# A change to a kernel

A Trainium2 kernel in raw Bass. Each change is traced through the code before it is run; then its result is given, and at the end why.

## The inputs

From the reference program:

~~~python
D_MODEL = 1024
BATCH = 1
SEQ = 128
DEPTH = 2
DEC_BATCH = 1
DEC_SEQ = 128
PAST_LEN = 128
GRID_W = 64
MA_HEADS = 4
MA_DK = 128
MA_DV = 128
MA_CHUNK = 64
NA_HEADS = 8
NA_DH = 64
NA_KR_MAX = 8
NA_KC = 16
NA_QB = 16
NA_KB = NA_QB + NA_KC
CTX_QBLOCK = 128
HG_HEADS = 4
HG_DK = 128
HG_DV = 128
HG_CHUNK = 32
BRANCH_W = 512
MA_W = MA_HEADS * MA_DK
NA_W = NA_HEADS * NA_DH
HG_W = HG_HEADS * HG_DK
N_GROUPS = 4
EXP_PER_GROUP = 4
N_EXPERTS = N_GROUPS * EXP_PER_GROUP
TOP_K_INNER = 2
D_EXPERT = 512
ROPE_BASE = 10000.0
LN_EPS = 1e-5
RMS_EPS = 1e-6
DEEPNORM_ALPHA = (2 * DEPTH) ** 0.25
DEEPNORM_BETA = (8 * DEPTH) ** -0.25
IN_SIZES = (MA_W, MA_W, MA_HEADS * MA_DV, MA_HEADS * MA_DV,
            MA_HEADS, MA_HEADS, MA_HEADS, MA_HEADS,
            NA_W, NA_W, NA_W,
            HG_W, HG_W, HG_W, HG_HEADS * HG_DV, HG_HEADS * HG_DV,
            D_MODEL, D_MODEL, D_MODEL)
N_IN = sum(IN_SIZES)
kernel_name = "hybrid_mlstm_natten_hgrn2_hmoe_diffusion_step"
~~~

The reference program's inputs, by name, type and shape:

~~~text
x_prompt: float32 [1, 128, 1024]
x_sample: float32 [1, 128, 1024]
c: float32 [1, 1024]
cache_na_k: float32 [1, 2, 8, 128, 64]
cache_na_v: float32 [1, 2, 8, 128, 64]
state_mlstm_C: float32 [1, 2, 2, 4, 128, 128]
state_mlstm_n: float32 [1, 2, 2, 4, 128]
state_mlstm_m: float32 [1, 2, 2, 4]
state_hgrn: float32 [1, 2, 2, 4, 128, 128]
c_ctx: float32 [1024]
w_mod: float32 [2, 1024, 6144]
b_mod: float32 [2, 6144]
w_in: float32 [2, 1024, 9232]
b_in: float32 [2, 9232]
mlstm_fbias: float32 [2, 2, 4]
hgrn_lb_logits: float32 [2, 2, 512]
na_rpb: float32 [2, 8, 15, 31]
w_branch: float32 [2, 3, 512, 1024]
w_out: float32 [2, 1024, 1024]
ln_g: float32 [2, 2, 1024]
ln_b: float32 [2, 2, 1024]
w_rg: float32 [2, 1024, 4]
w_re: float32 [2, 1024, 16]
w_e1: float32 [2, 16, 1024, 512]
w_e3: float32 [2, 16, 1024, 512]
w_e2: float32 [2, 16, 512, 1024]
~~~

## The kernel

This version passes the check below. Parts that the changes do not touch are left out, as marked.

~~~python
from contextlib import ExitStack
import numpy as np
import concourse.bass as bass
from concourse import mybir
F32 = mybir.dt.float32
BF16 = mybir.dt.bfloat16
U8 = mybir.dt.uint8
I32 = mybir.dt.int32
ALU = mybir.AluOpType
ACT = mybir.ActivationFunctionType
X = mybir.AxisListType.X
P = 128
# ... lines 13 to 19 left out
NAH, NAD = 8, 64
BT = W // P
NE = 16
FE = 512
GRID_W = 64
NEG = -1.0e30
# ... lines 26 to 29 left out
NSCALE = NAD ** -0.5
RING = 3
# ... lines 32 to 41 left out
assert N_IN % RING == 0
CI, CF_F, CF_B, CQ, AQ, AK, AV, AO, BQ, BK, BV, CG = range(12)
BY_FEATURE = (CF_F, CF_B, CQ, BQ, BK)
CHUNK_COL = [5136, 3600, 4112, 4624, 0, 512, 1024, 1536, 2064, 2576, 3088, 5648] + [6160 + W * j for j in range(6)]
GATES_COL = 2048
GATE_BUF = [CF_F, CF_B, CQ, CI, AQ, AK]
# ... lines 48 to 60 left out
def ring_order(l):
# ... lines 62 to 67 left out
    return [("none", l, i) for i in range(-len(order) % RING)] + order
RING_ORDER = [ring_order(l) for l in range(DEPTH)]
AT = [{item: i for i, item in enumerate(order)} for order in RING_ORDER]
# ... lines 71 to 73 left out
assert all(n % RING == 0 for n in FIRST_EXPERT)
EXPERT_LOADS = [NE // 2 - 2, NE // 2 - 1, NE // 2]
EVEN_IN_RING = [0, 0, 1]
LOADED = [[sum(n // RING + EXPERT_LOADS[r] for n in FIRST_EXPERT[:l]) for r in range(RING)] for l in range(DEPTH)]
# ... lines 78 to 97 left out
assert HEAD_LDATA == SLOT
# ... lines 99 to 114 left out
def ready_quarter(chunk, g):
    return 4 * chunk + (4 if chunk in BY_FEATURE else 2 * g + 2)
# ... lines 117 to 123 left out
        q += 1 + SPARE.get(r[:2], SPARE.get(r[0], 0))
    return at
def h_needs(r):
    kind, g, _ = r
    return {"prep": [(CQ, g)], "out": [(CI, g)], "gate": [(CG, g)]}.get(kind, [])
def t_needs(r):
    kind, g, _ = r
# ... lines 131 to 142 stand in the diff
READ = {"C11 first": 1, "C11": 2, "C12 first": 3, "C22 first": 4, "C12 second": 5, "C22": 6, "C12": 7}
SUM = {"T1": 1, "T2": 2, "T3": 3, "T4": 4}
HALF = W // 2
BR_ORDER = ["A11 B11", "A12 B21", "S2 T2", "S1 T1", "S3 T3", "S4 B22", "A22 T4"]
BR_DONE = {"A11 B11": 1, "A12 B21": 2, "S2 T2": 3, "S1 T1": 4, "S3 T3": 5, "A22 T4": 6}
BR_SUMS_DVE = [(0, "T1"), (0, "T2"), (1, "T1"), (1, "T2")]
BR_SUMS_POOL = [(0, "T3"), (0, "T4"), (1, "T3"), (1, "T4"), (2, "T1"), (2, "T2"), (2, "T3"), (2, "T4")]
BR_SUM_AT = [{"T1": 0, "T3": 2, "T2": 1, "T4": 3}, {"T1": 4, "T2": 5, "T3": 1, "T4": 0}, {"T1": 2, "T2": 3, "T3": 5, "T4": 4}]
BR_SUM_AFTER = {(1, "T3"): (0, "S2 T2"), (1, "T4"): (0, "S1 T1"), (2, "T1"): (0, "S3 T3"), (2, "T2"): (0, "A22 T4"),
                (2, "T3"): (1, "S2 T2"), (2, "T4"): (1, "S1 T1")}
# ... lines 153 to 159 left out
assert max(H_AT + T_AT) < TURN_AT and T_AT[0] <= LB_AT and ROTATE_AT >= ready_quarter(AK, 1) and LB_AT + 4 < H_AT[H_ROUNDS.index(("silu", 0, 0))]
assert A_SUMS_AT > max(H_AT)
FIRST_DECAY = T_ROUNDS.index(("decay", 0, 0))
assert T_AT[FIRST_DECAY] + 1 < T_AT[FIRST_DECAY + 1]
assert HEAD_AT <= min(H_AT[H_ROUNDS.index(("out", 1, 0))], *(T_AT[T_ROUNDS.index(r)] for r in (("inter", 1, 0), ("na_cache", 1, 0), ("na_scores", 1, 0))))
assert all(ready_quarter(12 + j, 0) - 1 > (H_AT[-3] if j < 4 else T_AT[T_ROUNDS.index(("gate", 1, 0))]) for j in range(6))
def build(nc, dram, out):
    ctx = ExitStack()
    with ctx:
        def sb(name, shape, dt=F32):
            return ctx.enter_context(nc.sbuf_tensor(name, shape, dt))
        def sem(name):
            return ctx.enter_context(nc.semaphore(name))
        ring = sb("ring", [P, RING, SLOT])
        bias_ring = sb("bias_ring", [P, RING, W])
# ... lines 175 to 179 left out
        ch = sb("ch", [P, G, 12, W])
# ... lines 181 to 205 left out
        a_sum = dict(zip(("S1", "S2", "S3", "S4"), (hbuf[:, i * W:(i + 1) * W].rearrange("p (k t) -> p k t", k=4) for i in range(4))))
        b_sum = dict(zip(("T1", "T2", "T3", "T4"), (hbuf[:, (4 + 2 * i) * W:(6 + 2 * i) * W].rearrange("p (k n) -> p k n", k=4) for i in range(4))))
        early_a_sum = dict(zip(("S1", "S2", "S3", "S4"), (spare[:, i, :].rearrange("p (k t) -> p k t", k=4) for i in range(4))))
# ... lines 209 to 214 left out
        dg = tbuf[:, 2 * W:4 * W].rearrange("p (d n) -> p d n", d=2)
        am = tbuf[:, 4 * W:5 * W]
        qTa = tbuf[:, 5 * W:6 * W]
        kTa = tbuf[:, 6 * W:7 * W]
        hs = tbuf[:, 7 * W:8 * W]
        na_s, na_pT, na_cT, na_k_back = em, dg, am, hs
        na_o = [qTa, kTa]
# ... lines 222 to 227 stand in the diff
        br_b_place = [ch[:, g, c:c + 2, :] for g, c in ((0, BQ), (0, BV), (0, AV), (1, AV), (1, BQ), (1, BV))]
        br_b_sum = [{t: br_b_place[at] for t, at in places.items()} for places in BR_SUM_AT]
        y_part = hbuf[:, 4 * W:8 * W].rearrange("p (g n) -> p g n", g=G)
        gated = hbuf[:, 8 * W:10 * W]
        h2tok = chf[:, 4 * W:8 * W].rearrange("p (g n) -> p g n", g=G)
        xgT = tbuf[:, 0:2 * W].rearrange("p (k s) -> p k s", k=KT)
        esig = tbuf[:, 2 * W:2 * W + FE // 2]
# ... lines 235 to 245 left out
        second_up = [values[:, :, :, :].rearrange("p g h n -> p (g h n)")[:, 0:2 * W], bias_ring[:, 0:2, :].rearrange("p r n -> p (r n)"),
# ... lines 247 to 312 left out
        psum = ctx.enter_context(nc.psum_tensor("psum", [P, 8, W], F32))
        PJ, EX, PP, T = 0, 2, 4, 6
        BRANCH = {b: [ch[:, g, c, :] for g in range(G)] for b, c in ((0, AO), (2, CG))}
        ON_CHAIN, ON_4, ON_5 = ("A11 B11", "S2 T2", "S3 T3", "A22 T4"), ("A12 B21", "S4 B22"), ("S1 T1",)
# ... lines 317 to 326 left out
        def bank(b, n=1):
# ... lines 328 to 338 left out
        def widen(engine, arrays, half, side):
            v = qk[:, arrays, :].rearrange("p d (m s n) -> p d m s n", s=2, n=half)[:, :, :, side, :]
            other = totals(half).rearrange("p d (m s) -> p d m s", s=2)[:, :, :, 1 - side]
            return engine.tensor_tensor(v, v, other.unsqueeze(3).to_broadcast([P, 2, W // (2 * half), half]), ALU.mult)
        def na_scores(a):
            return psum[:, T:T + 2, a * (W // 2):(a + 1) * (W // 2)].rearrange("p b (j n) -> p b j n", j=2)
        def over_heads(ap):
            return ap.unsqueeze(1).to_broadcast([P, HEADS, P])
        def over_cols(ap, n=P):
            return ap.unsqueeze(2).to_broadcast([P, 4, n])
# ... lines 349 to 355 left out
        ones = c_("ones").to_broadcast([P, P])
# ... lines 357 to 384 left out
        slot_loaded = [sem(f"slot_loaded{i}") for i in range(RING)]
        first_half_loaded = sem("first_half_loaded")
        next_half_loaded = sem("next_half_loaded")
        bias_loaded = [sem(f"bias_loaded{i}") for i in range(RING)]
# ... lines 389 to 409 left out
        proj_read = sem("proj_read")
        a_summed = sem("a_summed")
        b_summed = sem("b_summed")
        product_filled, product_read = sem("product_filled"), sem("product_read")
# ... lines 414 to 473 left out
        class Chain:
# ... lines 475 to 482 left out
            def close(self):
                assert self.n <= self.per, (self.s, self.n)
                if self.n < self.per:
                    self.eng.sem_inc(self.s, self.per - self.n)
        def proj(l, c, g):
            return l * (2 * N_IN) + (2 * RING + 2 * c + g + 1)
# ... lines 489 to 521 left out
        def br_b_block(l, b, name):
# ... lines 523 to 525 left out
            w = ring[:, AT[l]["branch", l, b] % RING, :].rearrange("p (k n) -> p k n", k=BT)
            return w[:, 2 * i:2 * i + 2, j * W:(j + 1) * W]
        def product_bank(c, p):
            if c not in LATE:
                return EARLY_CHAIN[c] if p in ON_CHAIN else EX if p in ON_4 else EX + 1
            return PJ + (c + 1) % 2 if p in ON_CHAIN else 4 if p in ON_4 else 5
        def a_block(name, sums=a_sum):
            if name in sums:
                return sums[name]
            i, j = int(name[1]) - 1, int(name[2]) - 1
# ... lines 536 to 542 stand in the diff
        def chunk_arrived(eng, l, c):
            i = AT[l]["in", l, c]
            eng.wait_ge(slot_loaded[i % RING], arrived(l, i))
        def sigmoid_at(q):
            if q % 2 == 0 or q < 4 * 12:
                return []
            n = (q - 4 * 12) // 2
# ... lines 550 to 556 left out
        def used(l, i):
            return BASE[l] + (RING + i + 1)
        def used_e(l, e, i, j):
            at = 0 if isinstance(e, int) and (e, i, j) == (0, 0, 0) else ((-1, 1, 4), (2, 3, 5 if isinstance(e, int) and e == NE - 2 else 6))[i][j]
            return e * 3 + (BASE[l] + RING + FIRST_EXPERT[l] + at + 1)
        def ring_e(l, j):
            return j
        def arrived_e(l, e, j):
            first_odd = LOADED[l][j] + FIRST_EXPERT[l] // RING + EVEN_IN_RING[j]
            return e * 8 + (first_odd * 16 - 8)
        def first_down_arrived(l):
            return (LOADED[l][2] + FIRST_EXPERT[l] // RING + 1) * 16
# ... lines 569 to 596 left out
        def arrived(l, i):
            return (LOADED[l][i % RING] + i // RING + 1) * 16
# ... lines 599 to 628 left out
        T_CHUNK = {(kind, g): (c, 1 if c in BY_FEATURE else g) for g in range(G)
                   for kind, c in (("turn", AK), ("read_f", AV), ("na_back", BK), ("na_scores", BK), ("na_out", BV))}
        block = ctx.enter_context(nc.Block())
        @block.sync
        def _(sp):
            def load(l, i):
                kind, item_l, n = RING_ORDER[l][i]
                j = i % RING
# ... lines 637 to 646 left out
            def gates(l, sub):
                r = mod_row(GATE[sub], 0, 0)
                sp.wait_ge(rows_stored, l * 16 + 16 + (16 if (l, sub) == (1, 1) else 0))
                sp.dma_start(gate_b[sub].rearrange("p a n -> p (a n)"),
                             row_mem[l, r * W:(r + 2 * G) * W].unsqueeze(0).to_broadcast([P, 2 * G * W])).then_inc(ln_loaded, 16)
# ... lines 652 to 659 left out
            def first_chunk(l, i):
                j = i % RING
# ... lines 662 to 664 left out
                if l == 0:
                    sp.wait_ge(slot_used, BASE[l] + (i + 2))
                    sp.dma_start(ring[:, (i + 1) % RING, 0:SLOT // 2], dram["stream"][stream_slot("in", l, 1), :, 0:SLOT // 2]).then_inc(next_half_loaded, 16)
# ... lines 668 to 670 left out
            def second_chunk_end(i):
                j = i % RING
# ... lines 673 to 681 left out
            for l in range(DEPTH):
                for i, (kind, _, c) in enumerate(RING_ORDER[l]):
# ... lines 684 to 689 left out
                    if kind == "in":
                        sp.wait_ge(proj_read, l * (2 * N_IN) + (2 * c + 2))
                        if c in BY_FEATURE:
                            sp.dma_start(bias_ring[:, c % RING, 0:HEADS], dram["b_in"][l * N_IN + c, 0].rearrange("(h p) -> p h", p=P), allow_slow_non_contiguous=True)\
                              .then_inc(bias_loaded[c % RING], 16)
                        else:
                            if c == 0 and l:
                                sp.wait_ge(layer_mods_filled, l)
                            sp.dma_start(bias_ring[:, c % RING, :], dram["b_in"][l * N_IN + c]).then_inc(bias_loaded[c % RING], 16)
# ... lines 699 to 707 left out
                    if (kind, c) == ("branch", 2):
                        sp.wait_ge(product_filled, filled(l, LATE[-1], "A22 T4"))
# ... lines 710 to 723 left out
                sp.wait_ge(br_filled, br_done(l, 1, "A22 T4"))
# ... lines 725 to 728 left out
                sp.wait_ge(br_filled, br_done(l, 2, "A22 T4"))
# ... lines 730 to 803 left out
        def _(pe):
            pe.sem_inc(slot_used, RING)
# ... lines 806 to 831 left out
            def layer_mod(j):
                pe.wait_ge(layer_mods_loaded[j], 16 * (1 if j else len(second_up)))
                by_tile = lambda v: [v[:, at:at + W] for at in range(0, v.shape[-1], W)]
# ... lines 835 to 842 left out
            def early_columns(part):
                pe.wait_ge(rows_added, part + 1)
# ... lines 845 to 866 left out
            for l in range(DEPTH):
                def h_round(n):
# ... lines 869 to 881 left out
                    if kind == "out":
                        pe.wait_ge(proj_read, proj(l, CI, g))
                        if g == 0:
                            for d in range(2):
                                for h in range(HEADS):
                                    hp = slice(h * P, (h + 1) * P)
                                    pe.matmul(psum[:, EX + d, hp], k_tok[:, d, hp], ch[:, g, CI, hp], start=True, stop=True)
                        for h in range(HEADS):
                            hp = slice(h * P, (h + 1) * P)
                            mm = pe.matmul(psum[:, PP, hp], att[:, hp], ch[:, g, CI, hp], start=True, stop=(g == 0))
# ... lines 892 to 895 left out
                def t_round(n):
# ... lines 897 to 910 left out
                    if kind in ("max", "decay"):
                        v = ig if kind == "max" else mx
                        for d in range(2):
                            for h, hp in enumerate(tiles):
                                mm = pe.transpose(psum[:, T + d, hp], v[:, d, g, h:h + 1].to_broadcast([P, P]), ident)
                    if kind == "turn":
                        if g == 1:
                            pe.wait_ge(rotated, l + 1)
                        turn(T, ch[:, g, AQ, :])
                        mm = turn(T + 1, ch[:, g, AK, :])
# ... lines 921 to 923 left out
                    if kind in ("read_f", "read_b"):
                        d = 0 if kind == "read_f" else 1
                        if (d, g) == (0, 1):
                            for h, hp in enumerate(tiles):
                                pe.matmul(psum[:, T + 1, 304 + 2 * h:306 + 2 * h], qTa[:, hp], l_("n0")[:, h::HEADS], start=True, stop=True)
                        for h, hp in enumerate(tiles):
                            mm = pe.matmul(psum[:, T + h // 2, (h % 2) * (P + 1):(h % 2 + 1) * (P + 1)], em[:, d, hp], values[:, g, h, :],
                                           start=True, stop=True)
                    if kind == "inter":
                        for d in range(2):
                            for h, hp in enumerate(tiles):
                                mm = pe.matmul(psum[:, T + d, hp], qTa[:, hp], C0[:, d, h, :], start=True, stop=True)
                    if kind == "state":
                        for h, hp in enumerate(tiles):
# ... lines 938 to 941 left out
                    if kind == "na_back":
                        mm = turn(T, ch[:, 0, BK, :])
                    if kind == "na_cache":
                        mm = turn(T, l_("ck"))
                    if kind == "na_scores":
                        for a in range(1 + g):
                            for j, jp in enumerate(tiles[2 * i:2 * i + 2]):
                                for o in (0, NAD):
                                    keys = na_cT[o:o + NAD, jp] if a else ch[o:o + NAD, g, BK, jp]
                                    mm = pe.matmul(na_scores(a)[:, o // NAD, j, :], ch[o:o + NAD, g, BQ, jp], keys, start=True, stop=True)
# ... lines 952 to 955 left out
                    if kind == "na_out":
                        for j in range(2):
                            for a in range(1 + g):
                                for o in range(2):
                                    head, jp = 4 * i + 2 * j + o, tiles[2 * o + j]
                                    v = (l_("cv") if a else ch[:, g, BV, :])[:, head * NAD:(head + 1) * NAD]
# ... lines 962 to 992 left out
                def before_first_chunk(q):
                    g, part = q // 2, q % 2
                    if l == 0:
                        if part == 0:
# ... lines 997 to 1007 left out
                    elif part == 0:
# ... lines 1009 to 1020 left out
                def product(c, p):
                    early = c not in LATE
                    first = c == (EARLY[l] if early else LATE)[0]
                    before = c if first else c - 1
                    if p == "A11 B11":
                        slot(l, "in", l, c)
                        if early:
# ... lines 1028 to 1030 left out
                    if p == "A12 B21":
                        if not first:
                            pe.wait_ge(product_read, evacuated(l, before, "C12"))
                        elif early:
                            pe.wait_ge(proj_read, proj(l, c - 1, 0))
                    if p == "S2 T2":
                        pe.wait_ge(a_summed, 2 * l + (1 if early else 2))
                        pe.wait_ge(b_summed, summed(l, c, "T2"))
                        pe.wait_ge(product_read, evacuated(l, c, "C11 first"))
                    if p == "S1 T1":
                        if first and not early:
# ... lines 1042 to 1044 left out
                    if p == "S3 T3":
                        pe.wait_ge(b_summed, summed(l, c, "T3"))
                        pe.wait_ge(product_read, evacuated(l, c, "C12 first"))
                    if p == "S4 B22":
                        pe.wait_ge(b_summed, summed(l, c, "T4"))
                        pe.wait_ge(product_read, evacuated(l, c, "C11"))
                    if p == "A22 T4":
# ... lines 1052 to 1065 stand in the diff
                    lm, m = MODS_AFTER[l][c]
                    w = slot(l, "mod", lm, m)
                    pe.wait_ge(rows_added, added(lm, m) - 1)
                    mod_products(w, m, FAST_MODS if c in LATE else MODS, True, True).then_inc(slot_used, 1)
                for q in ([0, 2, 1, 3] if l == 0 else [0, 1, 2, 3]) + list(range(4, QUARTERS)):
                    c, g, part = q // 4, (q // 2) % 2, q % 2
                    if c == 0:
# ... lines 1073 to 1095 left out
                    if (c, part) == (0, 0):
                        pe.wait_ge(first_half_loaded, l * 16 + 16)
                        w = ring[:, AT[l]["in", l, c] % RING, :].rearrange("p (k n) -> p k n", k=KT)
                    else:
                        w = slot(l, "in", l, c)
                    if part == 0 and c:
                        pe.wait_ge(proj_read, proj(l, c - 1, g))
                    if c in BY_FEATURE:
                        b, half_done = PROJ_BANK.get((l, c), (PJ, PJ + 1))[g], (l, c) in PROJ_BANK
                        for k in range(KT // 2 if half_done else 0, KT):
                            mm = pe.matmul(psum[:, b, part * G * P:(part + 1) * G * P], w[:, k, (2 * g + part) * P:(2 * g + part + 1) * P],
                                           hT[:, k, :], start=(k == 0), stop=(k == KT - 1), skip_group_check=half_done)
                    else:
                        for k in range(4 * part, 4 * part + 4):
# ... lines 1110 to 1112 left out
                    if part:
# ... lines 1114 to 1122 left out
                def branch_product(b, p):
                    if p == "A11 B11":
# ... lines 1125 to 1131 left out
                    if p == "A12 B21" and b:
                        pe.wait_ge(*((proj_read, proj(l, N_IN - 1, 1)) if b == 1 else (mod_ready, l + 2)))
                    if p == "S2 T2":
                        pe.wait_ge(br_a_summed, l * N_BR + max(BR_A_SUMS[b], 2))
                        pe.wait_ge(*br_sums(l, b, "T2"))
                        pe.wait_ge(br_copied, br_copies(l, b, "C11"))
                    if p == "S3 T3":
                        pe.wait_ge(*br_sums(l, b, "T3"))
                        pe.wait_ge(br_copied, br_copies(l, b, "C12"))
                    if p == "S4 B22":
                        pe.wait_ge(*br_sums(l, b, "T4"))
                        pe.wait_ge(br_read, br_reads(l, b, "C11"))
                    if p == "A22 T4":
# ... lines 1145 to 1151 left out
                    mm.then_inc(slot_used if p == "S4 B22" else br_filled, 1)
                for b in range(N_BR):
                    for p in BR_ORDER:
                        if (b, p) == (2, "A22 T4"):
                            turn_y(0, 0, "C11")
                        branch_product(b, p)
                def out_half(hf, part):
                    w = slot(l, "out", l, hf)
                    for k in range(KT // 2 * part, KT // 2 * (part + 1)):
# ... lines 1161 to 1178 left out
                def route(g, tile_by_tile=False):
                    for n, k in enumerate((0, 1, 4, 2, 5, 3, 6, 7)):
# ... lines 1181 to 1226 left out
                def gather_split(n, part, first=False):
# ... lines 1228 to 1238 left out
                def gather(n, part, at):
                    pe.wait_ge(pick_ready, n + 2)
                    pe.wait_ge(xg_ready, n + part if at == XG else n)
# ... lines 1242 to 1246 left out
                by_tile = lambda v: [v[:, at:at + FE] for at in range(0, v.shape[-1], FE)]
# ... lines 1248 to 1416 left out
        def _(act):
# ... lines 1418 to 1432 left out
            for l in range(DEPTH):
# ... lines 1434 to 1436 left out
                def h_round(n):
# ... lines 1438 to 1447 left out
                    elif kind == "silu":
                        act.wait_ge(h_forget, l * G + (g + 1))
                        act.activation(qk[:, K_F::3, :], f_T, ACT.Copy, scale=-1.0, bias=1.0).then_inc(h_act, 1)
# ... lines 1451 to 1468 left out
                    elif kind == "gate":
                        act.wait_ge(proj_read, proj(l, CG, g))
                        s = hbuf[:, 0:W]
                        act.activation(s, ch[:, g, CG, :], ACT.Exp, scale=-1.0).then_inc(h_exp, 1)
# ... lines 1473 to 1475 left out
                def t_round(n):
# ... lines 1477 to 1511 left out
                    elif kind == "gate":
# ... lines 1513 to 1515 left out
                        act.activation(am, ch[:, g, AO, :], ACT.Exp, scale=-1.0).then_inc(t_back, 1)
# ... lines 1517 to 1526 left out
                    elif kind == "na_scores":
                        act.wait_ge(t_half, half(l, n))
                        for a in range(1 + g):
                            for j in range(4):
                                jp = slice(j * P, (j + 1) * P)
                                from_psum = a == 1 or g == 0
                                ins = act.activation(na_s[:, a, jp], na_scores(a)[:, j // 2, j % 2, :] if from_psum else na_s[:, a, jp], ACT.Exp,
                                                     bias=n_mb[:, j:j + 1], scale=NSCALE if from_psum else 1.0,
                                                     accum_out=n_sum[:, a, j:j + 1])
                        ins.then_inc(t_act, 1)
                    elif kind == "na_probs":
# ... lines 1538 to 1540 left out
                        act.activation(na_share.rearrange("p (j o n) -> p j o n", j=2, o=2),
                                       n_sum[:, 0, :].rearrange("p (o j) -> p j o", o=2).unsqueeze(3).to_broadcast([P, 2, 2, NAD]), ACT.Copy)                           .then_inc(t_act, 1)
# ... lines 1543 to 1551 left out
                def sigmoid_head(c, g):
# ... lines 1553 to 1555 left out
                    act.activation(sig, ch[:, g, GATE_BUF[c - 12], :], ACT.Exp, scale=-1.0).then_inc(sig_exp, 1)
# ... lines 1557 to 1568 left out
                for q in range(QUARTERS):
# ... lines 1570 to 1584 left out
                    if q == 4 * BV + 3:
                        act.wait_ge(proj_read, proj(l, c, 0))
                        act.dma_start(out["na_v"][l].rearrange("h t n -> t h n"),
                                      ch[:, 0, c, :].rearrange("p (h n) -> p h n", h=NAH)).then_inc(kv_stored, 16)
# ... lines 1589 to 1705 left out
        def _(dve):
# ... lines 1707 to 1709 left out
            dve.sem_inc(proj_read, 2 * RING)
# ... lines 1711 to 1723 left out
            for l in range(DEPTH):
# ... lines 1725 to 1747 left out
                if l == 0:
                    dve.wait_ge(b_rows_loaded, DEPTH * 16)
                    for part in range(2):
                        dve.wait_ge(early_filled, part + 1)
                        if part:
                            dve.wait_ge(rows_added, part)
                        tt(rows[:, 0, :], rows[:, 0, :], bank(T), ALU.add).then_inc(rows_added, 1)
                        dve.wait_ge(cols_filled, part + 1)
# ... lines 1756 to 1765 left out
                def h_round(n):
# ... lines 1767 to 1772 left out
                    elif kind == "silu":
# ... lines 1774 to 1777 left out
                        link(stt(out=f_T, in0=h_sig, scalar=TINY, in1=h_tmp, op0=ALU.max, op1=ALU.subtract), h_forget)
                        link(tt(q_T, ch[:, g, CQ, :], hsig[:, 2 * W:3 * W], ALU.mult))
# ... lines 1780 to 1798 left out
                    elif kind == "gate":
# ... lines 1800 to 1803 left out
                        link(tt(s, s, ch[:, g, CG, :], ALU.mult))
                        tt(ch[:, g, CG, :], s, o_norm[:, g, :], ALU.mult).then_inc(h_dve, 1)
                def t_round(n):
                    kind, g, i = T_ROUNDS[n]
                    dve.wait_ge(t_pe, l * NT + (n + 1))
                    if kind == "forget":
# ... lines 1810 to 1812 left out
                        for d in range(2):
                            tt(ig[:, d, :, :], z[:, d, :, 0, :], b[:, d, 0, :].unsqueeze(1).to_broadcast([P, G, 4]), ALU.add)
                            link(tt(fz[:, d, :, :], z[:, d, :, 1, :], b[:, d, 1, :].unsqueeze(1).to_broadcast([P, G, 4]), ALU.add))
                            link(tt(fz[:, d, :, :], fz[:, d, :, :], fb[:, d, :].unsqueeze(1).to_broadcast([P, G, 4]), ALU.add))
# ... lines 1817 to 1822 left out
                        tt(lf, fz, fn, ALU.subtract).then_inc(t_dve, 1)
                    elif kind == "cumsum":
                        flat = [v.rearrange("p d g h -> p (d g h)") for v in (bc, ig)]
                        link(dve.tensor_copy(flat[0], psum[:, T, 0:16]))
                        tt(flat[1], flat[1], flat[0], ALU.subtract).then_inc(t_dve, 1)
# ... lines 1828 to 1832 left out
                    elif kind == "decay":
                        for d in range(2):
                            ins = tt(heads(em[:, d, :]), over_heads(mask[1 - d]), heads(bank(T + d)), ALU.subtract)
                            if g == 0:
                                last = (P - 1) * (1 - d)
                                ins = tt(ws[:, d, :], ig[:, d, g, :], heads(bank(T + d))[:, :, last], ALU.subtract)
# ... lines 1839 to 1847 left out
                    elif kind in ("read_f", "read_b"):
# ... lines 1849 to 1865 left out
                        ins = tt(o, sums[:, :, :, 0:P], pairs(rr[:, d, :]).unsqueeze(3).to_broadcast([P, 2, 2, P]), ALU.mult)
# ... lines 1867 to 1877 left out
                    elif kind == "gate":
# ... lines 1879 to 1881 left out
                        tt(ch[:, g, AO, :], am, hs, ALU.mult).then_inc(t_dve, 1)
# ... lines 1883 to 1909 left out
                def a_sums(sums):
                    link(tt(sums["S1"], a_block("A21"), a_block("A22"), ALU.add))
                    link(tt(sums["S2"], sums["S1"], a_block("A11"), ALU.subtract))
                    tt(sums["S3"], a_block("A11"), a_block("A21"), ALU.subtract)
                    tt(sums["S4"], a_block("A12"), sums["S2"], ALU.subtract).then_inc(a_summed, 1)
                def branch_a_sums(b):
# ... lines 1916 to 1921 left out
                    block, to = lambda name: br_a_block(b, name), br_a_sum[b]
                    link(tt(to["S1"], block("A21"), block("A22"), ALU.add))
                    link(tt(to["S2"], to["S1"], block("A11"), ALU.subtract))
                    tt(to["S3"], block("A11"), block("A21"), ALU.subtract)
                    tt(to["S4"], block("A12"), to["S2"], ALU.subtract).then_inc(br_a_summed, 1)
                def branch_b_sum(b, t):
                    block = lambda name: br_b_block(l, b, name)
                    if t == "T1":
                        i = AT[l]["branch", l, b]
                        dve.wait_ge(slot_loaded[i % RING], arrived(l, i))
                        dve.wait_ge(br_turned, l * 2 + 2)
                        left, right = "B12", "B11"
                    else:
                        dve.wait_ge(*br_sums(l, b, "T1"))
                        left, right = "B22", "T1"
                    tt(br_b_sum[b][t], block(left), block(right), ALU.subtract).then_inc(br_b_dve, 1)
                def sigmoid_plus(c, g):
                    dve.wait_ge(sig_exp, l * 12 + ((c - 12) * 2 + g + 1))
                    ts(sig, sig, 1.0, LN_MAX, ALU.add, ALU.min).then_inc(sig_plus, 1)
# ... lines 1941 to 1964 stand in the diff
                    if part == 1:
# ... lines 1966 to 1972 stand in the diff
                        tt(out(1, 2), out(1, 2), p_("S1 T1"), ALU.add).then_inc(product_read, 1)
                    if part == 2:
                        done("S3 T3")
                        own("C22 first")
                        tt(out(2, 2), out(2, 2), p_("S3 T3"), ALU.add).then_inc(product_read, 1)
                        own("C12 second")
                        dve.wait_ge(slot_used, used(l, AT[l]["in", l, c]))
                        tt(out(1, 2), out(1, 2), p_("S4 B22"), ALU.add).then_inc(product_read, 1)
                    if part == 3:
                        if c in MODS_AFTER[l]:
                            lm, m = MODS_AFTER[l][c]
                            dve.wait_ge(slot_used, used(l, AT[l]["mod", lm, m]))
                            dve.wait_ge(rows_added, added(lm, m) - 1)
                            tt(rows[:, lm, :], rows[:, lm, :], bank(MODS if early else FAST_MODS), ALU.add).then_inc(rows_added, 1)
                        own("C12")
                        dve.sem_inc(proj_read, 1)
                        if c + 1 in FAST[l]:
                            first_sums(c + 1)
                        done("A22 T4")
                        tt(by_tile(out(2, 1)), by_tile(p_("A22 T4")), bias[0], ALU.add).then_inc(proj_read, 1)
                for q in range(QUARTERS):
                    if q == T_AT[0]:
# ... lines 1995 to 2000 stand in the diff
                        dve.wait_ge(lb_loaded, l * 16 + 16)
                        link(tt(lb_m, lb_e[:, :, 0, :], lb_e[:, :, 1, :], ALU.max))
                        for j in range(DEPTH):
                            ins = tt(lb_e[:, :, j, :], lb_e[:, :, j, :], lb_m, ALU.subtract)
                        ins.then_inc(lb_max, 1)
                    if q == LB_AT + 2 and l == 0:
                        dve.wait_ge(lb_exp, l * 2 + 1)
                        tt(lb_m, lb_e[:, :, 0, :], lb_e[:, :, 1, :], ALU.add).then_inc(lb_sum, 1)
                    if q == LB_AT + 4:
                        if l == 0:
                            dve.wait_ge(lb_exp, 2)
                            link(tt(lb_m, lb_m, lb_e[:, :, 1, :], ALU.mult))
# ... lines 2013 to 2019 stand in the diff
                        else:
                            dve.wait_ge(proj_filled, plain(l, c))
                            dve.wait_ge(bias_loaded[c % RING], l * (N_IN // RING * 16) + (c // RING + 1) * 16)
                        if c == AV:
                            ins = tt(values[:, g, :, 0:P], heads(bank(PJ + g)), heads(bias_ring[:, c % RING, :]), ALU.add)
                        elif c in BY_FEATURE:
                            blocks = slice(2 * g * P, (2 * g + 2) * P)
                            ins = tt(ch[:, :, c, blocks].rearrange("p g (j t) -> p g j t", j=2),
                                     bank(PROJ_BANK.get((l, c), (PJ, PJ + 1))[g]).rearrange("p (j g t) -> p g j t", j=2, g=G),
                                     bias_ring[:, c % RING, 2 * g:2 * g + 2].unsqueeze(1).unsqueeze(3).to_broadcast([P, G, 2, P]), ALU.add)
                        else:
                            ins = tt(ch[:, g, c if c < 12 else GATE_BUF[c - 12], :], bank(PJ + g), bias_ring[:, c % RING, :], ALU.add)
# ... lines 2032 to 2039 left out
                    if q == EARLY_A_AT:
# ... lines 2041 to 2044 left out
                        a_sums(early_a_sum)
                    if q == EARLY_B_AT[l]:
                        first_sums(EARLY[l][0])
                    if q == A_SUMS_AT:
                        dve.wait_ge(h_dve, l * NH + NH)
                        a_sums(a_sum)
# ... lines 2051 to 2059 left out
                    if q == TURN_AT + 2:
                        branch_b_sum(0, "T1")
                        branch_b_sum(0, "T2")
                branch_a_sums(2)
                sigmoid_plus(N_IN - 1, 0)
                def branch(b):
# ... lines 2066 to 2068 left out
                    gate = lambda c: ch[:, int(c[1]) - 1, GATE_BUF[2 * b + int(c[2]) - 1], :]
# ... lines 2070 to 2085 left out
                    done("A12 B21")
# ... lines 2087 to 2090 left out
                    if b == 0:
                        sigmoid_plus(N_IN - 1, 1)
                        branch_b_sum(1, "T1")
                    copied("C12")
                    done("S1 T1")
                    add("C12", BR_B)
                    if b == 0:
                        branch_b_sum(1, "T2")
# ... lines 2099 to 2108 left out
                    done("A22 T4")
# ... lines 2110 to 2139 left out
                def normalise(sub, g):
                    link(dve.bn_aggr(bn2[:, g, :], bn6[:, g, :, :].rearrange("p a b -> p (a b)")))
                    ts(rstd[:, g, :], bn2[:, g, 1:2], LN_EPS, None, ALU.add).then_inc(ln_var, 1)
                    link(stt(out=x[:, g, :], in0=x[:, g, :], scalar=bn2[:, g, 0:1], in1=lnb[sub][:, 0, :], op0=ALU.subtract, op1=ALU.mult))
# ... lines 2144 to 2157 left out
                def first_max(sel, val, mx_, pre):
                    n = val.shape[2]
                    wide = lambda v: v.unsqueeze(3).to_broadcast([P, G, n, 4])
                    link(dve.tensor_reduce(mx_, val, X, ALU.max))
                    link(tt(sel, val, wide(mx_), ALU.is_equal))
                    link(tt(sel, sel, c_("first").unsqueeze(1).unsqueeze(1).to_broadcast([P, G, n, 4]), ALU.mult))
# ... lines 2164 to 2166 left out
                in_group = r_sel.unsqueeze(3).to_broadcast([P, G, 4, 4])
# ... lines 2168 to 2172 left out
                tt(r_d, lg[:, :, 0:4], r_m1[:, :, 0:1].to_broadcast([P, G, 4]), ALU.subtract).then_inc(rt_half, 1)
                link(tt(r_gap, r_m2, r_m1[:, :, 1:5], ALU.subtract))
# ... lines 2175 to 2208 left out
                def split_tokens(g):
                    dve.wait_ge(h2_high, l + 1)
                    dve.wait_ge(h2_split, l * G + g)
                    tt(h2_rest, h2tok[:, g, :], h2_parts[:, 0, g, :], ALU.subtract).then_inc(h2_left, 1)
                    dve.wait_ge(h2_left, l * G + (g + 1))
                    dve.wait_ge(h2_middle, l * G + (g + 1))
                    tt(h2_parts[:, 2, g, :], h2_rest, h2_parts[:, 1, g, :], ALU.subtract).then_inc(h2_split, 1)
# ... lines 2216 to 2236 left out
                def left_of_high(n, i):
                    dve.wait_ge(out_high, n + 1)
                    tt(e_out, e_out, e_parts[i][:, 0, :], ALU.subtract).then_inc(out_left, 1)
                def left_of_middle(n, i):
                    dve.wait_ge(out_left, n + 1)
                    dve.wait_ge(out_middle, n + 1)
                    tt(e_parts[i][:, 2, :], e_out, e_parts[i][:, 1, :], ALU.subtract).then_inc(eout_ready, 1)
# ... lines 2244 to 2359 left out
        def _(pool):
            tt = pool.tensor_tensor
            pool.wait_ge(const_loaded, 16)
            for l in range(DEPTH):
# ... lines 2364 to 2383 left out
                def t_round(n):
                    kind, g, i = T_ROUNDS[n]
                    pool.wait_ge(t_pe, l * NT + (n + 1))
                    if kind == "max":
                        pool.wait_ge(t_dve, l * NT + (n + 1))
                        tt(mt[:, :, g, :], bc[:, :, g, :], mx[:, :, g, :], ALU.add)
                        tt(wi[:, :, g, :], m0[:, :, g, :], mx[:, :, g, :], ALU.subtract).then_inc(t_pool, 1)
# ... lines 2391 to 2417 left out
                def branch_b_sum(b, t):
                    block = lambda name: br_b_block(l, b, name)
                    if (b, t) == BR_SUMS_POOL[0]:
                        pool.wait_ge(*br_sums(l, 0, "T2"))
                        pool.wait_ge(br_a_summed, l * N_BR + N_BR)
                    if (b, t) in ((1, "T3"), (2, "T1")):
                        i = AT[l]["branch", l, b]
                        pool.wait_ge(slot_loaded[i % RING], arrived(l, i))
                    if (b, t) in ((1, "T3"), (2, "T3")):
                        pool.wait_ge(*br_sums(l, b - 1, "T4"))
                    if (b, t) in BR_SUM_AFTER:
                        pool.wait_ge(br_filled, br_done(l, *BR_SUM_AFTER[b, t]))
                    if t in ("T2", "T4"):
                        pool.wait_ge(*br_sums(l, b, "T1" if t == "T2" else "T2"))
                    left, right = {"T1": ("B12", "B11"), "T2": ("B22", "T1"), "T3": ("B22", "B12"), "T4": ("B21", "T2")}[t]
                    tt(br_b_sum[b][t], block(left), block(right), ALU.subtract).then_inc(br_b_pool, 1)
# ... lines 2434 to 2495 left out
def kernel(**inputs):
# ... lines 2497 to 2510 left out
    for l in range(DEPTH):
# ... lines 2512 to 2530 left out
        bias = v["na_rpb"][l].reshape(NAH, -1)[:, np.maximum(where, 0)]
        bias = np.where(where[None] >= 0, bias, np.float32(NEG))
# ... lines 2533 to 2575 left out
~~~

## The check

Each version is built for the chip and then run in the instruction-level simulator with its race detector on. The run must end, and the outputs must be finite and agree with the reference within bounds. A version can fail by a data race, a semaphore race, a deadlock, NaN or inf, wrong values, a read of memory that it has not written, or a refusal by the build. The simulator fills memory that was never written with NaN and refuses most reads of bytes that still belong to an earlier tile. The race detector takes semaphore waits and drains, with what follows from them, as order. Queue order serves between TensorE's matmuls and transposes, except in the row-tile case below; on another engine it does not order a compute instruction's write after an earlier compute instruction's read, whatever the distance. It also counts as data races, when nothing orders them, two engines on one PSUM bank and 32-partition quadrant, reads included; two matmuls from different row tiles of one tiling mode into one bank and quadrant; and two Pool instructions in which different Q7 cores both read or both write the same 16 partitions, the cores being counted from each operand's start partition. A wait on an engine's compute instruction covers its earlier compute instructions. Most reads of SBUF or PSUM bytes last written under another tensor's name are refused, padding included.

## Change 1, to the kernel above

~~~diff
--- before.py
+++ after.py
@@ -131,12 +131,12 @@
     return {"turn": [(AK, g)], "read_f": [(AV, g)], "gate": [(AO, g)], "na_back": [(BK, 0)], "na_scores": [(BQ, g), (BK, g)], "na_out": [(BV, g)]}.get(kind, [])
 TURN_AT = QUARTERS - 4
 LATE = list(range(13, N_IN))
-EARLY = [[2, 3], [1, 2, 3]]
+EARLY = [[2, 3, AQ], [1, 2, 3, AQ]]
 FAST = [early + LATE for early in EARLY]
 PLAIN = [[c for c in range(N_IN) if c not in chunks] for chunks in FAST]
 EARLY_A_AT, EARLY_B_AT = 1, [5, 1]
-EARLY_CHAIN = {1: 0, 2: 1, 3: 4}
-assert all(c in BY_FEATURE for early in EARLY for c in early)
+EARLY_CHAIN = {1: 0, 2: 1, 3: 4, AQ: 1}
+assert all(c in BY_FEATURE + (AQ,) for early in EARLY for c in early)
 A_SUMS_AT = 4 * LATE[0] - 3
 FAST_ORDER = [["A11 B11", "A12 B21"], ["S2 T2", "S1 T1"], ["S3 T3", "S4 B22"], ["A22 T4"]]
 DONE = {"A11 B11": 1, "A12 B21": 2, "S2 T2": 3, "S1 T1": 4, "S3 T3": 5, "A22 T4": 6}
@@ -222,6 +222,8 @@
         na_share = em[:, 0, 0:2 * P]
         parts = tbuf[:, 0:G * P]
         chf = ch[:, :, :, :].rearrange("p g c n -> p (g c n)")
+        query_b_sum = {f"T{i + 1}": ch[:, i // 2, c:c + 2, :].rearrange("p c n -> p (c n)").rearrange("p (k n) -> p k n", k=4)
+                       for i, c in enumerate((BQ, BV, BQ, BV))}
         pair_of_tiles = lambda v: v.rearrange("p (k t) -> p k t", k=2)
         br_a_sum = [dict(zip(("S1", "S2", "S3", "S4"), (pair_of_tiles(v[:, i * HALF:(i + 1) * HALF]) for v in places for i in range(2))))
                     for places in ((am, hs), (spare[:, 0, :], spare[:, 1, :]), (spare[:, 2, :], spare[:, 3, :]))]
@@ -536,7 +538,7 @@
             return hT[:, 4 * j:4 * j + 4, i * P:(i + 1) * P]
         def b_block(l, c, name):
             if name in b_sum:
-                return b_sum[name]
+                return query_b_sum[name] if c == AQ else b_sum[name]
             i, j = int(name[1]) - 1, int(name[2]) - 1
             w = ring[:, AT[l]["in", l, c] % RING, :].rearrange("p (k n) -> p k n", k=KT)
             return w[:, 4 * i:4 * i + 4, j * HALF:(j + 1) * HALF]
@@ -1052,14 +1054,15 @@
                         pe.wait_ge(product_read, evacuated(l, c, "C22"))
                     a, b = p.split()
                     on_top = p in ON_CHAIN[1:]
-                    for part in range(2 if early else 1):
+                    by_feature = c in BY_FEATURE
+                    for part in range(2 if by_feature else 1):
                         for k in range(4):
                             w = b_block(l, c, b)[:, k, :]
-                            if early:
+                            if by_feature:
                                 mm = pe.matmul(psum[:, product_bank(c, p), part * P:(part + 1) * P], w[:, part * P:(part + 1) * P],
                                                a_block(a, early_a_sum)[:, k, :], start=(k == 0 and part == 0 and not on_top), stop=(k == 3), skip_group_check=True)
                             else:
-                                mm = pe.matmul(psum[:, product_bank(c, p), 0:HALF], a_block(a)[:, k, :], w,
+                                mm = pe.matmul(psum[:, product_bank(c, p), 0:HALF], a_block(a, early_a_sum if early else a_sum)[:, k, :], w,
                                                start=(k == 0 and not on_top), stop=(k == 3), skip_group_check=on_top)
                     mm.then_inc(slot_used if p == "S4 B22" else product_filled, 1)
                 def fast_mod(c):
@@ -1941,24 +1944,24 @@
                 def first_sums(c):
                     chunk_arrived(dve, l, c)
                     block = lambda name: b_block(l, c, name)
-                    tt(b_sum["T1"], block("B12"), block("B11"), ALU.subtract).then_inc(b_summed, 1)
+                    tt(block("T1"), block("B12"), block("B11"), ALU.subtract).then_inc(b_summed, 1)
                     dve.wait_ge(b_summed, summed(l, c, "T1"))
-                    tt(b_sum["T2"], block("B22"), b_sum["T1"], ALU.subtract).then_inc(b_summed, 1)
+                    tt(block("T2"), block("B22"), block("T1"), ALU.subtract).then_inc(b_summed, 1)
                 def fast_part(c, part):
                     block = lambda name: b_block(l, c, name)
                     early = c not in LATE
                     out = lambda i, j: ch[:, i - 1, c if early else GATE_BUF[c - 12], (j - 1) * HALF:j * HALF]
-                    by_tile = lambda v: v.rearrange("p (f t) -> p f t", f=2) if early else v
+                    by_tile = lambda v: v.rearrange("p (f t) -> p f t", f=2) if c in BY_FEATURE else v
                     done = lambda p: dve.wait_ge(product_filled, filled(l, c, p))
                     own = lambda p: dve.wait_ge(product_read, evacuated(l, c, p))
                     p_ = lambda p: psum[:, product_bank(c, p), 0:HALF]
-                    bias = [bias_ring[:, c % RING, 2 * j:2 * j + 2].unsqueeze(2).to_broadcast([P, 2, P]) if early
+                    bias = [bias_ring[:, c % RING, 2 * j:2 * j + 2].unsqueeze(2).to_broadcast([P, 2, P]) if c in BY_FEATURE
                             else bias_ring[:, c % RING, j * HALF:(j + 1) * HALF] for j in range(2)]
                     if part == 0:
                         dve.wait_ge(bias_loaded[c % RING], l * (N_IN // RING * 16) + (c // RING + 1) * 16)
                         done("A11 B11")
                         tt(by_tile(out(1, 1)), by_tile(p_("A11 B11")), bias[0], ALU.add).then_inc(product_read, 1)
-                        tt(b_sum["T3"], block("B22"), block("B12"), ALU.subtract).then_inc(b_summed, 1)
+                        tt(block("T3"), block("B22"), block("B12"), ALU.subtract).then_inc(b_summed, 1)
                         own("C11 first")
                         done("A12 B21")
                         tt(out(1, 1), out(1, 1), p_("A12 B21"), ALU.add).then_inc(product_read, 1)
@@ -1966,7 +1969,7 @@
                         done("S2 T2")
                         tt(by_tile(out(1, 2)), by_tile(p_("S2 T2")), bias[1], ALU.add).then_inc(product_read, 1)
                         dve.wait_ge(b_summed, summed(l, c, "T2"))
-                        tt(b_sum["T4"], block("B21"), b_sum["T2"], ALU.subtract).then_inc(b_summed, 1)
+                        tt(block("T4"), block("B21"), block("T2"), ALU.subtract).then_inc(b_summed, 1)
                         done("S1 T1")
                         tt(by_tile(out(2, 2)), by_tile(p_("S1 T1")), bias[1], ALU.add).then_inc(product_read, 1)
                         own("C12 first")
@@ -1995,6 +1998,8 @@
                         dve.wait_ge(ldata_loaded, l * 16 + 16)
                     if q == HEAD_AT:
                         dve.wait_ge(ldata_head_loaded, l * 16 + 16)
+                    if q // 4 == AQ:
+                        fast_part(AQ, q % 4)
                     in_order(h_round, t_round, q)
                     if q == LB_AT and l == 0:
                         assert DEPTH == 2
@@ -2013,7 +2018,8 @@
                         link(ts(lb, lb_m, l_("past")[:, 1:2], None, ALU.mult))
                     c, g = q // 4, (q // 2) % 2
                     if c in FAST[l]:
-                        fast_part(c, q % 4)
+                        if c != AQ:
+                            fast_part(c, q % 4)
                     elif q % 2:
                         if g:
                             dve.wait_ge(slot_used, used(l, AT[l]["in", l, c]))
~~~

### Trace

1. The diff, hunk by hunk.
 - Tables: `EARLY` gains AQ in both layers, `EARLY_CHAIN[AQ]` is 1, and the assert admits AQ. `FAST` and `PLAIN` follow, with any count derived from them.
 - `query_b_sum`: four views of `ch` at chunks BQ/BK and BV/CG, g = 0 and 1.
 - `b_block`: for AQ it returns those views.
 - `product`: the orientation now follows `c in BY_FEATURE`; an early token-major chunk takes `early_a_sum`.
 - `first_sums` and `fast_part`: T1 to T4 are written through `block(...)`; `by_tile` and `bias` follow `BY_FEATURE`.
 - DVE loop: `fast_part(AQ, ...)` runs before `in_order`, and the later call skips AQ.

2. Indices. `range(12)` gives CQ=3, AQ=4, AK=5, BQ=8, BK=9, BV=10, CG=11. So `EARLY` is [2,3,4] and [1,2,3,4], still ascending and contiguous, which `before = c if first else c - 1` needs: for AQ it is 3, a fast chunk in both layers. AQ takes quarters 16 to 19.

3. Shapes of `query_b_sum`. T1 is g=0 chunks 8:10, T2 g=0 10:12, T3 g=1 8:10, T4 g=1 10:12. Each has 2 × 512 = 1024 columns, viewed as k=4, n=256. `b_block` from the ring gives `w[:, 4*i:4*i+4, j*HALF:...]`, also [P,4,256]. The four do not overlap, and all stay inside the 12 chunks. These are SBUF operands for DVE and PE, so they are legal.

4. Product orientation for AQ. The `else` arm gives lhsT `a_block(a, early_a_sum)[:, k, :]`, [128,128 tokens], rhs `w` [128,256], out `psum[:, bank, 0:HALF]`. Rows are tokens, and `out(i, j)` is `ch[:, i-1, AQ, (j-1)*256:...]`, the same token-major layout as plain `ch[:, g, c, :]`. Bias is `bias_ring[:, 1, j*HALF:...]`; sync loads a full row there because AQ is not in `BY_FEATURE`. Would a LATE chunk change? LATE starts at 13, outside `BY_FEATURE` (1,2,3,8,9), so its arms stay as they were. Values agree.

5. Are S1 to S4 the early ones? PE waits `a_summed` for `2 * l + 1` when early, matching `a_sums(early_a_sum)` at `EARLY_A_AT` = 1. These live in `spare[:, i, :]` and must now survive through quarter 19 instead of 15. The printed writer of `spare` afterwards is `branch_a_sums`, at the layer's end. Other users of `spare` may sit among left-out lines and cannot be judged.

6. Bank 1 for AQ's chain. Its previous holder is chunk 2. Does `A11 B11` of chunk 4 overwrite it while DVE reads? DVE's last read for chunk 2 is in its part 3. During chunk 3, PE waits `product_read` for `evacuated(l, 3, "C11 first")`, incremented by DVE after that read; a wait on a compute instruction covers earlier compute instructions on that engine. Closed before chunk 4. After AQ, AK with g=1 writes bank 1 only after `proj(l, AQ, 1)`, which is the `then_inc(proj_read, 1)` of the `A22 T4` read. AK with g=0 writes bank 0 after `proj(l, AQ, 0)`.

7. Banks 2 and 3. `A12 B21` goes to EX after `evacuated(l, 3, "C12")`, DVE's seventh read of chunk 3, covering chunk 3's `S4 B22` and `S1 T1` reads. `S4 B22` waits for "C11" of AQ. Chain steps S2 T2, S3 T3 and A22 T4 wait for "C11 first", "C12 first" and "C22". The Trainium skill's PSUM page makes two engines on one bank and quadrant an error; each handover here carries a wait.

8. HGRN rounds also use EX and PP. `h_needs` lets "prep" start once CQ is ready, at `ready_quarter(CQ)` = 16, so rounds may fall in quarters 16 to 19. Could a PE round write EX while AQ's products occupy it? `fast_part(AQ)` now precedes `in_order`, so a DVE round increment at quarter q comes after DVE's reads of that quarter. A PE round waiting on such an increment is then ordered behind them, if the increment is on a compute instruction. The actual `H_AT` values and PE waits in lines 869-881 are left out; an overlap cannot be shown or excluded. The printed order supports the arrangement.

9. Does that reorder deadlock? DVE at 16 waits for `A11 B11` and `A12 B21`. PE needs for these chunk 4's slot and chunk 3's evacuation, both earlier in DVE's order. At 17, S2 T2 needs "C11 first" and T2; S1 T1 is an EX+1 product. At 18, S4 B22 needs T4, issued in part 1. At 19, A22 T4 needs "C22", read in part 2 or at latest before `done("A22 T4")`. None of the printed waits needs DVE's round of the same quarter. PE rounds of the quarter lie in left-out lines. No printed cycle.

10. First sums of AQ. In chunk 3's part 3, `if c + 1 in FAST[l]` now holds, so `first_sums(4)` runs at quarter 15 and waits for chunk 4's arrival. Chunk 4's slot comes from the ring item three earlier. That is at newest the modulation after chunk 2 if mods intervene, or chunk 1 if not; it is released before this point. Chunk 3's remaining `A22 T4` is not a condition. No cycle. After AQ, 5 is not in FAST, so nothing extra fires.

11. Who still holds `ch` chunks 8 to 11 at quarter 15? Within the layer, DVE writes BQ onward only from quarter 32, so no current contents are lost. From layer 0, places 0 and 1 were written by DVE for branch 0, then by Pool for branch 1; places 4 and 5 by DVE for branch 1 and Pool for branch 2. PE read those, and DVE waits `done("A22 T4")` in `branch(b)`, after Pool's sums through `br_sums`. The `na_v` DMA from `ch[:, 0, BV, :]` reads bytes that DVE's branch-0 T2 already rewrote, so whatever order that rewrite has also holds here. Expert-phase uses of `chf` beyond chunks 4 to 7 are left out.

12. End of the new buffers. DVE's read of T1 (making T2) is covered by `dve.wait_ge(b_summed, summed(l, c, "T2"))`. Its read of T2 (making T4) is covered through PE's T4 wait and the final `done`. PE's last reads are covered by `done("A22 T4")`. So the plain writes to BQ and later chunks at quarter 32 are ordered after them, and overwrite all four views before consumers read.

13. T3 and T4 written over older data: T3 and T4 are separate places from T1 and T2, so no write meets a live read. PE's waits for `summed(..., "T3")` and `"T4"` order its reads. The old hbuf sums are untouched by AQ, leaving hbuf to the rounds.

14. Counts. `proj_read` gets two per chunk (`sem_inc` after `own("C12")`, then `A22 T4`), as plain gives one per g. The first comes when `out(1, *)` is complete, so a g=0 consumer is right. `slot_used` gets one at `S4 B22`, and DVE waits for `used(l, ...)` before reading it. AQ is ready later than `ready_quarter` assumes for g=0, but no need in `h_needs` or `t_needs` names AQ; "turn" names AK and `ROTATE_AT >= ready_quarter(AK, 1)`. A modulation after AQ goes to MODS on both PE and DVE, since `early` and `c not in LATE` agree.

15. Weighing. No printed line fails. The riskiest accesses are the EX banks shared with the early HGRN rounds, closed as far as printed by `fast_part(AQ, q % 4)` before `in_order`, and the reuse of `ch`, closed by `done("A22 T4")`. Left-out users of `spare` and EX leave a possible data race as the main alternative. The forecast is a pass.

Verdict before the run: it passes the check (chance of passing: 66 in 100).

### Result

The version passed the check.

## Why change 1 passed

A near version failed with a data race:

~~~text
PsumBankConflict: PSUM bank conflict (core 0): PE WRITE(psum) and the earlier DVE READ(psum) both use PSUM bank 0, partitions 0-31, and nothing orders them: the earlier instruction is DVE instruction #106 and engine PE is only synchronized with DVE instructions through #105.
Prior Instruction I-6650 : DVE TensorTensor wait:S[product_filled]>=18 out=[dt.float32@ch_set+8192:[[12288, 128], [1, 256]]] in=[dt.float32@psum_set:[[4096, 128], [1, 256]], dt.float32@bias_ring_set+512:[[1536, 128], [1, 256]]] op=AluOpType.add  update:S[proj_read]++1
[cut]
~~~

From that version to this one:

~~~diff
--- before.py
+++ after.py
@@ -136,5 +136,5 @@
 PLAIN = [[c for c in range(N_IN) if c not in chunks] for chunks in FAST]
 EARLY_A_AT, EARLY_B_AT = 1, [5, 1]
-EARLY_CHAIN = {1: 0, 2: 1, 3: 4, AQ: 0}
+EARLY_CHAIN = {1: 0, 2: 1, 3: 4, AQ: 1}
 assert all(c in BY_FEATURE + (AQ,) for early in EARLY for c in early)
 A_SUMS_AT = 4 * LATE[0] - 3
~~~

Bank choice for AQ's chain is the tightest place. DVE raises `proj_read` twice for AQ: a bare `dve.sem_inc(proj_read, 1)` after `own("C12")`, then again on the instruction that reads `p_("A22 T4")`. AK follows as a plain chunk. PE writes bank PJ = 0 for g=0 after `pe.wait_ge(proj_read, proj(l, c - 1, g))`, which the bare increment satisfies while AQ's last product is still unread. It writes bank 1 for g=1 only after the second increment.

`EARLY_CHAIN = {1: 0, 2: 1, 3: 4, AQ: 1}` therefore puts the late read where the later wait covers it. With `AQ: 0` the message names the read: element 8192 of `ch` is 6144 + 4 × 512, the AQ slice of g=1; `bias_ring` at 512 is row 1 = 4 % 3; `psum` at 0 is bank 0; `product_filled` ≥ 18 is three chunks of six in layer 0. PE knew DVE only through #105. The PE instruction is cut off, so AK's g=0 matmul is the likely writer.

The deciding rule is the check's, given by the message: two engines on one bank and quadrant need order. The Trainium skill's PSUM page makes it a hardware error.

The trace in hindsight. The forecast was right. Step 6 decided it, by setting bank 1 against `proj(l, AQ, 1)` and bank 0 against `proj(l, AQ, 0)`; step 15 nevertheless ranked EX and `ch` as riskiest.

Step 5, "through quarter 19 instead of 15": the last early sum used is S4 in `S4 B22`, part 2, so quarter 18 instead of 14. Step 12, "plain writes to BQ and later chunks at quarter 32": `elif q % 2` makes the first 33.

Step 10's slot history, step 8's rounds and step 5's other users of `spare` rested on left-out lines. The pass settles these doubts about EX and `spare` for the simulated run only.

To carry over. When a chunk is moved to products whose last PSUM read follows an early semaphore increment, check which bank the next chunk writes on that increment, and keep the late read in the bank guarded by the second one.
